# A change to a kernel

A Trainium2 kernel in raw Bass. Each change is traced through the code before it is run; then its result is given, and at the end why.

## The inputs

From the reference program:

~~~python
D_MODEL = 1024
BATCH = 1
SEQ = 512
DEPTH = 2
N_META = 16
HG_HEADS = 8
HG_KDIM = 128
HG_VDIM = 128
HG_WIDTH = HG_HEADS * HG_VDIM
HG_QK_WIDTH = HG_HEADS * HG_KDIM
CHUNK = 16
AT_HEADS = 8
AT_HEAD_DIM = 64
AT_WIDTH = AT_HEADS * 2 * AT_HEAD_DIM
MIX_WIDTH = HG_WIDTH + AT_WIDTH
Q_BLOCK = 128
ROPE_THETA = 10000.0
NORM_EPS = 1e-6
F_FLOOR = 1e-30
IN_COLS = (HG_QK_WIDTH, HG_QK_WIDTH, HG_QK_WIDTH, HG_WIDTH, HG_WIDTH,
           AT_WIDTH, AT_WIDTH, AT_WIDTH, AT_WIDTH)
IN_WIDTH = 9216
kernel_name = "hymba_hgrn2_diffattn_encoder"
_drawn_inputs = setup_inputs
def setup_inputs(seed: int = 0) -> dict:
    key = jax.random.key(seed)
    ks = jax.random.split(key, 10)
    f32 = jnp.float32
    return {
        "x": jax.random.normal(ks[0], (BATCH, SEQ, D_MODEL), f32),
        "meta_tokens": jax.random.normal(ks[1], (N_META, D_MODEL), f32),
        "norm_g": 1.0 + 0.02 * jax.random.normal(ks[2], (DEPTH, D_MODEL), f32),
        "w_in": jax.random.normal(ks[3], (DEPTH, D_MODEL, IN_WIDTH), f32) * D_MODEL ** -0.5,
        "hg_lb_logits": jax.random.normal(ks[4], (DEPTH, 2, HG_QK_WIDTH), f32),
        "hg_norm_g": 1.0 + 0.02 * jax.random.normal(ks[5], (DEPTH, HG_VDIM), f32),
        "diff_lambda": 0.1 * jax.random.normal(ks[6], (DEPTH, 4, AT_HEAD_DIM), f32),
        "diff_subln_g": 1.0 + 0.02 * jax.random.normal(ks[7], (DEPTH, 2 * AT_HEAD_DIM), f32),
        "w_out": jax.random.normal(ks[8], (DEPTH, MIX_WIDTH, D_MODEL), f32) * MIX_WIDTH ** -0.5,
        "final_norm_g": 1.0 + 0.02 * jax.random.normal(ks[9], (D_MODEL,), f32),
    }
def setup_inputs(seed=0):
    import zlib
    import numpy as np
    out = dict(_drawn_inputs(seed))
    spreads = {}
    factors = {'hg_norm_g': 4.737, 'diff_subln_g': 6.23, 'final_norm_g': 2.855}
    for name, (base, spread) in spreads.items():
        noise = np.random.default_rng([zlib.crc32(name.encode()), seed]).standard_normal(out[name].shape)
        drawn = base * np.exp(spread * noise) if base else spread * noise
        out[name] = jnp.asarray(drawn.astype(out[name].dtype))
    for name, factor in factors.items():
        out[name] = (out[name] * factor).astype(out[name].dtype)
    return out
~~~

## The kernel

This version passes the check below. Parts that the changes do not touch are left out, as marked.

~~~python
import math
from contextlib import ExitStack
import concourse.bass as bass
import numpy as np
from concourse import mybir
P = 128
DEPTH = 2
D_MODEL = 1024
N_META = 16
SEQ = 512
T = N_META + SEQ
HALF = T // 2
HG_HEADS = 8
AT_HEADS = 8
AT_HEAD_DIM = 64
HEADS = HG_HEADS + AT_HEADS
KT = D_MODEL // P
IN_TILES = 9216 // P
OUT_TILES = D_MODEL // P
NORM_EPS = 1e-6
F_FLOOR = 1e-30
ROPE_THETA = 10000.0
N_CHUNKS = SEQ // P
LEVELS = 8
META_LEVELS = 5
HG_TILES = ("zf", "zb", "q", "v", "g")
AT_TILES = ("aq", "ak", "av", "ag")
STAGE_USE = {"zf": 0, "zb": 1, "g": 2, "aq": 0, "ak": 1, "ag": 2}
TOTALS_AT = {}
_at = 0
for _m in (2, 4, 8, 16, 32, 64, 128):
    TOTALS_AT[_m] = _at
    _at += T // _m
TOTALS = _at
def layer_units():
    units = []
    for c in range(HEADS):
        units += [(what, c, i, c - 1) for i, what in enumerate(HG_TILES if c < HG_HEADS else AT_TILES)]
        if c == HG_HEADS + 1:
            units += [("outA", c, j, c - 1) for j in range(OUT_TILES)]
    return units + [("outB", HEADS, j, HEADS - 1) for j in range(OUT_TILES)]
UNITS = layer_units()
LAYER_UNITS = len(UNITS)
FIRST_UNIT = {c: next(i for i, u in enumerate(UNITS) if u[1] == c and u[0] != "outA") for c in range(HEADS)}
OUT_A_END = max(i for i, u in enumerate(UNITS) if u[0] == "outA") + 1
OUT_B = LAYER_UNITS - OUT_TILES
TURN_KEYS = LEVELS + 1
HG_STEPS = LEVELS + 5
AT_STEPS = 2 * 6 + 1
DECAY_STEP = TURN_KEYS + 1
HG_FEED = (2, 3, 3, 3, 3, 3, 4, 4, 3, 3, 3, 4, 2)
AT_FEED = (3, 3, 3, 2, 2, 3, 2, 3, 2, 3, 2, 2, 2)
EARLY_K = KT - 1
EARLY_FED = EARLY_K + 4
STACK_AFTER = {FIRST_UNIT[c] + (12 if c == HG_HEADS + 1 else 6): c - HG_HEADS for c in range(HG_HEADS, HEADS)}
def steps_of(c):
    return HG_STEPS if c < HG_HEADS else AT_STEPS
def mix_step(c):
    return HG_STEPS - 2 if c < HG_HEADS else 3
def stack_step(c):
    return HG_STEPS - 2 if c < HG_HEADS else 2 * 5 - 1
def share_fed(c, s):
    shares = HG_FEED if c < HG_HEADS else AT_FEED
    return sum(shares[:s + 1]) / sum(shares)
def fed_units(c):
    fed = [i for i, u in enumerate(UNITS) if u[3] == c]
    return fed[0], fed[-1] + 1
def pieces_by(c, s):
    if s < 0:
        return 0
    first, last = fed_units(c)
    pieces = EARLY_FED if c == HEADS - 1 else (last - first) * KT
    return round(share_fed(c, s) * pieces)
def units_after(c, s):
    first, _ = fed_units(c)
    if c == HEADS - 1:
        return range(0)
    return range(first + pieces_by(c, s - 2) // KT, first + pieces_by(c, s - 1) // KT)
def units_left(c):
    return units_after(c, steps_of(c)) if c >= 0 else ()
def units_followed(c, s):
    def spread_out(c):
        return c > HG_HEADS
    if c == HG_HEADS - 1:
        first = fed_units(c)[0]
        units = {TURN_KEYS: [first], TURN_KEYS + 1: [first + 1, first + 2]}.get(s, [])
    elif not spread_out(c):
        units = [*units_after(c, s)]
    elif s % 2 == 1:
        units = [*units_after(c, s - 2), *units_after(c, s - 1)]
    else:
        units = []
    if s == 1 and c > 0:
        end = steps_of(c - 1)
        late = [i for t in (end - 2, end - 1) for i in units_after(c - 1, t)] if spread_out(c - 1) else []
        units = [*late, *units_left(c - 1), *units]
    return units
def encoder_trunk(nc, x_t, w_units, norm_g, lb_logits, hg_gain, lambdas, at_gain, final_g,
                  level_masks, identity, rope, out_t):
    f32 = mybir.dt.float32
    f32r = mybir.dt.float32r
    i32 = mybir.dt.int32
    ALU = mybir.AluOpType
    ACT = mybir.ActivationFunctionType
    X = mybir.AxisListType.X
    N_RAW = 2
    N_CUT = 3
    ctx = ExitStack()
    with ctx:
        def sb(name, shape, dt=f32):
            return ctx.enter_context(nc.sbuf_tensor(name, shape, dt))
        def sem(name):
            return ctx.enter_context(nc.semaphore(name))
        h = sb("h", [P, KT, T])
        u_hi = sb("u_hi", [P, KT, T], f32r)
        u_lo = sb("u_lo", [P, KT, T], f32r)
        mix_hi = sb("mix_hi", [P, 8, T], f32r)
        mix_lo = sb("mix_lo", [P, 8, T], f32r)
        w_raw = sb("w_raw", [P, N_RAW, KT, P])
        w_hi = sb("w_hi", [P, N_CUT, KT, P], f32r)
        w_lo = sb("w_lo", [P, N_CUT, KT, P], f32r)
        masks = sb("masks", [P, LEVELS - 1, P], i32)
        ident = sb("ident", [P, P])
# ... lines 124 to 137 left out
        decay = sb("decay", [P, 4, T])
# ... lines 139 to 165 left out
        proj = [ctx.enter_context(nc.psum_tensor(f"proj{i}", [P, 2, 512], f32)) for i in range(2)]
        pair = ctx.enter_context(nc.psum_tensor("pair", [P, 2, 512], f32))
        main = ctx.enter_context(nc.psum_tensor("main", [P, 512], f32))
        meta = ctx.enter_context(nc.psum_tensor("meta", [P, 512], f32))
# ... lines 170 to 176 left out
        lo_cut = sem("lo_cut")
        unit_done = sem("unit_done")
        evacuated = [sem(f"evacuated{i}") for i in range(2)]
# ... lines 180 to 210 left out
        pv_read = sem("pv_read")
        h_sq = sem("h_sq")
        h_sq_added = sem("h_sq_added")
        h_sq_summed = sem("h_sq_summed")
        u_ready = sem("u_ready")
        u_hi_ready = sem("u_hi_ready")
        u_lo_ready = sem("u_lo_ready")
        out_ready = sem("out_ready")
        bounds_ready = sem("bounds_ready")
        k_scaled = sem("k_scaled")
        stack_hi = sem("stack_hi")
        stack_lo = sem("stack_lo")
        stacked = sem("stacked")
        lb_exp = sem("lb_exp")
        lb_max = sem("lb_max")
        act_step = sem("act_step")
        dve_step = sem("dve_step")
        halves = (slice(0, HALF), slice(HALF, T))
        comps = (slice(0, AT_HEAD_DIM), slice(AT_HEAD_DIM, P))
        both = slice(0, HALF)
        def chunk(c):
            return slice(N_META + c * P, N_META + (c + 1) * P)
        def evac_count(t):
            return t // 2 + 1
        def squares(j):
            return slice((j % N_CHUNKS) * P, (j % N_CHUNKS + 1) * P)
        def two(ap):
            return ap.rearrange("p (h n) -> p h n", h=2)
        def block_half(x, m, half):
            first = 0 if m < N_META else N_META
            return x[:, :, first:T].rearrange("p a (b h m) -> p a b h m", h=2, m=m)[:, :, :, half, :]
        def block_totals(a, m, half):
            n = (T if m <= N_META else SEQ) // m
            skip = 1 if m == N_META else 0
            src = gate_f[:, a, 0:T] if m == 1 else \
                totals[:, a, TOTALS_AT[m] + skip:TOTALS_AT[m] + n]
            return src.rearrange("p a (b h) -> p a b h", h=2)[:, :, :, half]
        def u_out(k):
            if k < 4:
                return decay[:, k, N_META:T]
            return qkk[:, (k - 4) // 2, (k - 4) % 2, N_META:T]
        block = ctx.enter_context(nc.Block())
        @block.sync
        def _(sp):
            def stack_other(a):
                sp.wait_ge(stack_hi, 4 * (a + 1))
                for comp, rows in enumerate(comps):
                    sp.dma_start(k_stack[comps[1 - comp], comp, :].bitcast(f32),
                                 k_stack[rows, comp, :].bitcast(f32)).then_inc(stacked, 16)
                sp.wait_ge(stack_lo, 4 * a + 2)
                for comp, rows in enumerate(comps):
                    sp.dma_start(q_stack[comps[1 - comp], comp, :].bitcast(f32), gate_f[rows, 2, :])\
                        .then_inc(stacked, 16)
            for k in range(KT):
                sp.dma_start(h[:, k, :], x_t[:, k, :]).then_inc(x_in[k], 16)
            sp.dma_start(g_in[:, :, :], norm_g).then_inc(gain_in, 16)
            for u in range(DEPTH * LAYER_UNITS):
                if u == N_RAW:
                    for dst, src in ((ident[:, :], identity), (lb[:, :, :], lb_logits), (g_hg[:, :], hg_gain),
                                     (g_at[:, :], at_gain), (g_final[:, :], final_g),
                                     (masks[:, :, :], level_masks), (cos_sin[:, :, :], rope),
                                     (lam_in[:, :, :, :], lambdas)):
                        sp.dma_start(dst, src).then_inc(consts_in, 16)
                if u >= N_RAW:
                    sp.wait_ge(lo_cut, u - N_RAW + 1)
                sp.dma_start(w_raw[:, u % N_RAW, :, :], w_units[u]).then_inc(raw_in[u % N_RAW], 16)
                if u % LAYER_UNITS in STACK_AFTER:
                    stack_other(u // LAYER_UNITS * AT_HEADS + STACK_AFTER[u % LAYER_UNITS])
            for k in range(KT):
                sp.wait_ge(out_ready, k + 1)
                sp.dma_start(out_t[k], u_out(k)).then_inc(out_stored, 16)
            sp.wait_ge(out_stored, 16 * KT)
        @block.gpsimd
        def _(pool):
            pool.memset(ones[:, :], 1.0).then_inc(ones_set, 1)
            pool.memset(eps_count[:, :], D_MODEL * NORM_EPS).then_inc(ones_set, 1)
            pool.memset(o_sums[:, :], 0.0).then_inc(ones_set, 1)
            pool.memset(minus_half[:, :], -0.5).then_inc(ones_set, 1)
            def cut_low(u):
                pool.wait_ge(hi_cut, u + 1)
                pool.tensor_tensor(w_lo[:, u % N_CUT, :, :], w_raw[:, u % N_RAW, :, :],
                                   w_hi[:, u % N_CUT, :, :].bitcast(f32), ALU.subtract)\
                    .then_inc(lo_cut, 1)
            def set_decay(l, c):
                g = l * HG_HEADS + c
                if g > 0:
                    pool.wait_ge(qk_ready, 10 * g)
                if c == 0:
                    pool.wait_ge(h_sq_added, (l + 1) * (KT - 1))
                pool.memset(decay[:, 1, :], 1.0).then_inc(decay_set, 1)
                pool.memset(decay[:, 3, :], 1.0).then_inc(decay_set, 1)
            def invert_rms(n):
                pool.wait_ge(sq_ready, n + 1)
                if n > 0:
                    pool.wait_ge(o_scaled, n)
                pool.tensor_scalar(o_inv[:, :], o_sums[:, :], P * NORM_EPS, None, ALU.add)\
                    .then_inc(pool_step, 1)
                pool.wait_ge(pool_step, n + 1)
                pool.tensor_tensor(o_inv[:, :], o_inv[:, :], minus_half[:, :], ALU.pow)\
                    .then_inc(o_inv_ready, 1)
            def cut_mixed(n):
                pool.wait_ge(mix_hi_ready, n + 1)
                pool.tensor_tensor(mix_lo[:, n % 8, :], mixed_t[:, :],
                                   mix_hi[:, n % 8, :].bitcast(f32), ALU.subtract)\
                    .then_inc(mix_lo_ready, 1)
            for u in range(N_CUT):
                cut_low(u)
            for l in range(DEPTH):
                base = l * LAYER_UNITS
                def follow(units):
                    for i in units:
                        if base + i + N_CUT < DEPTH * LAYER_UNITS:
                            cut_low(base + i + N_CUT)
                set_decay(l, 0)
                follow(range(len(HG_TILES)))
                for c in range(HEADS):
                    n = l * HEADS + c
                    for s in range(steps_of(c)):
                        if s == mix_step(c) and c > 0:
                            cut_mixed(n - 1)
                        if s == DECAY_STEP and c + 1 < HG_HEADS:
                            set_decay(l, c + 1)
                        follow(units_after(c, s))
                    invert_rms(n)
                    follow(units_left(c))
                cut_mixed(l * HEADS + HEADS - 1)
                follow(range(OUT_B, LAYER_UNITS))
        @block.scalar
        def _(act):
            own = [0]
            first_squares = [0]
            def step(ins):
                own[0] += 1
                ins.then_inc(act_step, 1)
                return own[0]
            def cut_high(u):
                act.wait_ge(raw_in[u % N_RAW], 16 * (u // N_RAW + 1))
                if u >= N_CUT:
                    act.wait_ge(unit_done, u - N_CUT + 1)
                act.activation(w_hi[:, u % N_CUT, :, :], w_raw[:, u % N_RAW, :, :], ACT.Copy)\
                    .then_inc(hi_cut, 1)
            def square_h(n, k):
                if n == 0:
                    act.wait_ge(x_in[k], 16)
                else:
                    t = (n - 1) * LAYER_UNITS + OUT_B + k
                    act.wait_ge(evacuated[t % 2], evac_count(t))
                if k >= 4:
                    act.wait_ge(h_sq_added, n * (KT - 1) + max(k - 4, 1))
                act.activation(decay[:, k % 4, :], h[:, k, :], ACT.Square).then_inc(h_sq, 1)
            def root(n):
                act.wait_ge(h_sq_summed, n + 1)
                act.activation(two(sq[:, :]), pair[:, :, both], ACT.Sqrt, bias=eps_count[:, :])\
                    .then_inc(root_ready, 1)
            def load_root_table():
                step(act.activation(warm[:, :], eps_count[:, :], ACT.Sqrt))
            def set_decay(l, c):
                g = l * HG_HEADS + c
                act.wait_ge(stage_read, 3 * (l * HEADS + c) + 2)
                if g > 0:
                    act.wait_ge(qk_ready, 10 * g)
                act.activation(decay[:, 0:4:2, :], gate_f[:, 0:2, :], ACT.Copy).then_inc(decay_set, 1)
                act.activation(gate_f[:, 2, :], gate_f[:, 0, :], ACT.Copy).then_inc(decay_set, 1)
            def cut_u(l):
                for k in range(KT):
                    act.wait_ge(u_ready, l * KT + k + 1)
                    act.activation(u_hi[:, k, :], qk_dec[:, (k % 4) // 2, k % 2, :], ACT.Copy)\
                        .then_inc(u_hi_ready, 1)
            def evacuate(l, i):
                what, c, j, _ = UNITS[i]
                t = l * LAYER_UNITS + i
                src = proj[t % 2][:, :, both]
                if what in ("outA", "outB"):
                    act.wait_ge(unit_done, t + 1)
                else:
                    act.wait_ge(unit_done, t + 1)
                    use = (l * HEADS + c) * 3 + STAGE_USE.get(what, 0)
                    if what in HG_TILES and l * HG_HEADS + c > 0:
                        act.wait_ge(k_scaled, 2 * (l * HG_HEADS + c))
                    if what not in ("q", "v", "av") and use >= 2:
                        act.wait_ge(stage_read, use - 1)
                    a, b = two(stage[:, use % 2, 0, :]), two(stage[:, use % 2, 1, :])
                    done = evacuated[t % 2]
                    if what in ("zf", "zb"):
                        d = 0 if what == "zf" else 1
                        row = d * HG_HEADS + c
                        if t == 0:
                            act.wait_ge(bounds_ready, 1)
                        step(act.activation(a, src, ACT.Sigmoid))
                        act.activation(b, src, ACT.Sigmoid, scale=-1.0).then_inc(done, 1)
                        act.wait_ge(done, evac_count(t))
                        act.activation(qkk[:, c % 2, 1 + d, :], stage[:, use % 2, 1, :], ACT.Copy,
                                       scale=one_minus_lb[:, l, row:row + 1]).then_inc(k_scaled, 1)
                    elif what == "q":
                        act.activation(two(qkk[:, c % 2, 0, :]), src, ACT.Copy).then_inc(done, 1)
                    elif what in ("v", "av"):
                        act.activation(two(v_t[:, :]), src, ACT.Copy).then_inc(done, 1)
                    elif what in ("g", "ag"):
                        if what == "g":
                            step(act.activation(a, src, ACT.Sigmoid))
                        else:
                            step(act.activation(a, src, ACT.Tanh, scale=0.5))
                        act.activation(b, src, ACT.Copy).then_inc(done, 1)
                    else:
                        act.activation(a, src, ACT.Copy,
                                       scale=AT_HEAD_DIM ** -0.5 if what == "aq" else 1.0)\
                            .then_inc(done, 1)
                if t + N_CUT < DEPTH * LAYER_UNITS:
                    cut_high(t + N_CUT)
            def copy_v(n):
                act.wait_ge(v_turned, n + 1)
                step(act.activation(v_main[:, :, :], main[:, :].rearrange("p (c n) -> p c n", c=4), ACT.Copy))
                act.activation(v_meta[:, :], meta[0:N_META, 0:P], ACT.Copy).then_inc(v_ready, 1)
            def scale_output(n):
                act.wait_ge(o_inv_ready, n + 1)
                for j in range(N_CHUNKS + 1):
                    rows = P if j < N_CHUNKS else N_META
                    ins = act.activation(o_rows[0:rows, j, :], o_rows[0:rows, j, :], ACT.Copy,
                                         scale=o_inv[0:rows, j:j + 1])
                    if j < N_CHUNKS:
                        step(ins)
                    else:
                        ins.then_inc(o_scaled, 1)
            def copy_diagonal(g):
                act.wait_ge(level_done, g * LEVELS + 1)
                act.activation(score[:, :, :], pair[:, 0, :].rearrange("p (c n) -> p c n", c=N_CHUNKS),
                               ACT.Copy).then_inc(level_read, 1)
# ... lines 438 to 514 left out
            def stack_high(l, c):
                a = l * AT_HEADS + c - HG_HEADS
                act.wait_ge(stage_read, 3 * (l * HEADS + c) + 2)
                for i, stack in enumerate((q_stack, k_stack)):
                    for comp, rows in enumerate(comps):
                        act.activation(stack[rows, comp, :], gate_f[rows, i, :], ACT.Copy)\
                            .then_inc(stack_hi, 1)
            def round_mixed(l, c):
                n = l * HEADS + c
                if c >= HG_HEADS:
                    act.wait_ge(unit_done, l * LAYER_UNITS + OUT_A_END)
                act.wait_ge(mixed, n + 1)
                act.activation(mix_hi[:, c % 8, :], mixed_t[:, :], ACT.Copy).then_inc(mix_hi_ready, 1)
            act.wait_ge(ones_set, 4)
            load_root_table()
            for k in range(KT):
                square_h(0, k)
            cut_high(0)
            root(0)
            for u in range(1, N_CUT):
                cut_high(u)
            for l in range(DEPTH):
# ... lines 537 to 542 left out
                for i in range(len(HG_TILES)):
                    evacuate(l, i)
                    if i == 2:
                        set_decay(l, 0)
                for c in range(HEADS):
                    for s in range(steps_of(c)):
                        (hgrn if c < HG_HEADS else attend)(l, c, s)
                        if s == stack_step(c) and HG_HEADS <= c + 1 < HEADS:
                            stack_high(l, c + 1)
                        if s == mix_step(c) and c > 0:
                            round_mixed(l, c - 1)
                        if s == DECAY_STEP and c + 1 < HG_HEADS:
                            set_decay(l, c + 1)
                        for i in [*(units_left(c - 1) if s == 0 else ()), *units_after(c, s)]:
                            evacuate(l, i)
                round_mixed(l, HEADS - 1)
                act.wait_ge(act_step, own[0])
                load_root_table()
                for i in range(OUT_B, LAYER_UNITS):
                    evacuate(l, i)
                    square_h(l + 1, i - OUT_B)
                root(l + 1)
        @block.vector
        def _(dve):
            own = [0]
            def step(ins):
                own[0] += 1
                ins.then_inc(dve_step, 1)
                return own[0]
            def after(w):
                dve.wait_ge(dve_step, w)
            def prepare_lower_bounds():
# ... lines 575 to 583 left out
                dve.tensor_reduce(lam_sum[:, :, :].rearrange("p a b -> p (a b)"), lam_prod[:, :, :],
                                  axis=X, op=ALU.add).then_inc(lb_max, 1)
                dve.wait_ge(lb_exp, 1)
                w = step(dve.tensor_tensor(lb_work[:, 2, :], lb_work[:, 0, :], lb_work[:, 1, :], ALU.add))
                after(w)
                w = step(dve.reciprocal(lb_work[:, 3, :], lb_work[:, 2, :]))
# ... lines 590 to 612 left out
                after(w)
            def add_squares(n, k):
                dve.wait_ge(h_sq, n * KT + k + 1)
                if k > 1:
                    dve.wait_ge(h_sq_added, n * (KT - 1) + k - 1)
                dve.tensor_tensor(sq[:, :], decay[:, 0, :] if k == 1 else sq[:, :], decay[:, k % 4, :],
                                  ALU.add).then_inc(h_sq_added, 1)
            def invert_roots(n):
                dve.wait_ge(root_ready, n + 1)
                after(step(dve.reciprocal(sq[:, :], sq[:, :])))
# ... lines 623 to 637 left out
            def norm_out():
                invert_roots(DEPTH)
                for k in range(KT):
                    dve.scalar_tensor_tensor(u_out(k), h[:, k, N_META:T], g_final[:, k:k + 1],
                                             sq[:, N_META:T], ALU.mult, ALU.mult).then_inc(out_ready, 1)
            def follow(l, i):
                what, c, j, _ = UNITS[i]
                t = l * LAYER_UNITS + i
                n = l * HEADS + c
                if what in ("outA", "outB"):
                    dve.wait_ge(unit_done, t + 1)
                    dve.tensor_tensor(two(h[:, j, :]), two(h[:, j, :]), proj[t % 2][:, :, both], ALU.add)\
                        .then_inc(evacuated[t % 2], 1)
                    return
                if what in ("q", "v", "av"):
                    return
                use = n * 3 + STAGE_USE[what]
                dve.wait_ge(evacuated[t % 2], evac_count(t))
                if use:
                    dve.wait_ge(stage_read, use)
                a, b = stage[:, use % 2, 0, :], stage[:, use % 2, 1, :]
                if what in ("zf", "zb"):
                    d = 0 if what == "zf" else 1
                    row = d * HG_HEADS + c
                    oml = one_minus_lb[:, l, row:row + 1]
                    w = step(dve.tensor_scalar(a, a, oml, lb[:, l, row:row + 1], ALU.mult, ALU.add))
                    after(w)
                    dve.tensor_scalar(gate_f[:, d, :], a, F_FLOOR, None, ALU.max)\
                        .then_inc(stage_read, 1)
                elif what == "g":
                    dve.tensor_tensor(gates[:, c % 2, :], a, b, ALU.mult).then_inc(stage_read, 1)
                elif what == "ag":
                    dve.scalar_tensor_tensor(gates[:, c % 2, :], a, 1.0, b, ALU.add, ALU.mult)\
                        .then_inc(stage_read, 1)
                else:
                    d = 0 if what == "aq" else 1
                    w = step(dve.stream_shuffle(b, a, [r ^ 1 for r in range(32)]))
                    after(w)
                    step(dve.tensor_tensor(a, a, cos_sin[:, 0, :], ALU.mult))
                    w = step(dve.tensor_tensor(b, b, cos_sin[:, 1, :], ALU.mult))
                    after(w)
                    if c > HG_HEADS:
                        dve.wait_ge(stack_lo, 4 * (l * AT_HEADS + c - HG_HEADS))
                    dve.tensor_tensor(gate_f[:, d, :], a, b, ALU.add).then_inc(stage_read, 1)
            def stack_low(a):
                for i, stack in enumerate((q_stack, k_stack)):
                    for comp, rows in enumerate(comps):
                        dve.wait_ge(stack_hi, 4 * a + 2 * i + comp + 1)
                        low = gate_f[rows, 2, :] if i == 0 else k_low[rows, :]
                        dve.tensor_tensor(low, gate_f[rows, i, :], stack[rows, comp, :].bitcast(f32),
                                           ALU.subtract).then_inc(stack_lo, 1)
            def copy_level(g, lv):
                dve.wait_ge(level_done, g * LEVELS + lv + 1)
                src = pair[:, lv % 2, :].rearrange("p (c n) -> p c n", c=N_CHUNKS)
                dve.wait_ge(level_read, g * LEVELS + lv)
                mask = masks[:, lv - 1, :].unsqueeze(1).to_broadcast([P, N_CHUNKS, P])
                dve.copy_predicated(score[:, :, :], mask, src).then_inc(level_read, 1)
# ... lines 695 to 706 left out
            def level_products(g, c, lv, copied=None):
# ... lines 708 to 720 left out
                dve.tensor_tensor(block_half(dst, m, 0), block_half(qkk_c[:, 0:2, :], m, 0),
                                  block_half(decay[:, 2:4, :], m, 0), ALU.mult).then_inc(qk_ready, 1)
                if copied is not None:
                    copy_level(g, copied)
# ... lines 725 to 732 left out
                def spread(a, half):
                    t = block_totals(a, m, half)
                    return t.unsqueeze(3).to_broadcast([P, 2, n_pairs, m])
# ... lines 736 to 738 left out
                last_decay["first"] = step(dve.tensor_tensor(firsts, firsts, spread(slice(1, 3), 1), ALU.mult))
            def chain_back(g):
                dve.wait_ge(kv_done, 2 * g + 1)
                w = step(dve.tensor_copy(state_b[:, 3, :], pair[:, 0, 3 * P:4 * P]))
                at = TOTALS_AT[P]
                for j in (2, 1, 0):
                    after(w)
                    w = step(dve.scalar_tensor_tensor(state_b[:, j, :], state_b[:, j + 1, :],
                                                      totals[:, 1, at + j:at + j + 1],
                                                      pair[:, 0, j * P:(j + 1) * P], ALU.mult, ALU.add))
# ... lines 749 to 761 left out
            def scale_output(n):
                dve.wait_ge(o_inv_ready, n + 1)
                rows = o_rows[:, 0:N_CHUNKS, :]
                step(dve.tensor_tensor(rows, rows, o_inv[:, 0:N_CHUNKS].unsqueeze(2)
                                       .to_broadcast([P, N_CHUNKS, P]), ALU.mult))
                rows = o_rows[0:N_META, N_CHUNKS, :]
                dve.tensor_scalar(rows, rows, o_inv[0:N_META, N_CHUNKS:N_CHUNKS + 1], None, ALU.mult)\
                    .then_inc(o_scaled, 1)
            def gate_main(l, c):
                n = l * HEADS + c
                gain = g_hg[:, l:l + 1] if c < HG_HEADS else g_at[:, l:l + 1]
                dve.wait_ge(o_turned, 2 * n + 1)
                dve.wait_ge(stage_read, 3 * n + 3)
                if n > 0:
                    dve.wait_ge(mix_lo_ready, n)
                step(dve.scalar_tensor_tensor(mixed_t[:, N_META:T], main[:, :], gain,
                                              gates[:, c % 2, N_META:T], ALU.mult, ALU.mult))
            def gate_meta(l, c):
                gain = g_hg[:, l:l + 1] if c < HG_HEADS else g_at[:, l:l + 1]
                dve.wait_ge(o_turned, 2 * (l * HEADS + c) + 2)
                dve.scalar_tensor_tensor(mixed_t[:, 0:N_META], meta[:, 0:N_META], gain,
                                         gates[:, c % 2, 0:N_META], ALU.mult, ALU.mult).then_inc(mixed, 1)
            def hgrn(l, c, s):
                n, g = l * HEADS + c, l * HG_HEADS + c
                if s == 0:
                    dve.wait_ge(k_scaled, 2 * (g + 1))
                    dve.tensor_tensor(qk_dec[:, 0, 1, :], qkk[:, c % 2, 1, :], qkk[:, c % 2, 2, :],
                                      ALU.add).then_inc(qk_ready, 1)
                elif s < LEVELS:
                    level_products(g, c, s, copied=s - 2 if s >= META_LEVELS else None)
# ... lines 792 to 813 left out
            def row_max(a, i, comp):
                rows = P if i < 4 else N_META
                dve.wait_ge(s_done, a * 10 + 2 * i + comp + 1)
                dve.tensor_reduce(neg_max[0:rows, i % 2, comp:comp + 1], pair[0:rows, :, both],
                                  axis=mybir.AxisListType.XY, op=ALU.max, negate=True)\
                    .then_inc(max_ready, 1)
            def attend(l, c, s):
# ... lines 821 to 829 left out
                if comp == 0 and 1 <= i < 6:
# ... lines 831 to 840 left out
                    after(w)
                    e0, e1 = decay[r, 2 * (j % 2), :], decay[r, 2 * (j % 2) + 1, :]
                    dve.scalar_tensor_tensor(qk_dec[r, j % 2, 0, :], e1, row_inv[r, j % 2, 1:2], e0,
                                             ALU.mult, ALU.add).then_inc(p_ready, 1)
            for k in range(1, KT):
                add_squares(0, k)
            dve.wait_ge(gain_in, 16)
            for k in range(KT):
                dve.wait_ge(x_in[k], 16)
            after(step(dve.tensor_scalar(g_in[:, :, :], g_in[:, :, :], math.sqrt(D_MODEL), None, ALU.mult)))
            for l in range(DEPTH):
                norm_u(l)
                if l == 0:
                    prepare_lower_bounds()
                for i in range(len(HG_TILES) - 1):
                    follow(l, i)
                for c in range(HEADS):
                    for s in range(steps_of(c)):
                        (hgrn if c < HG_HEADS else attend)(l, c, s)
                        if c == 0 and s == 1:
                            follow(l, len(HG_TILES) - 1)
                        if s == stack_step(c) + 1 and HG_HEADS <= c + 1 < HEADS:
                            stack_low(l * AT_HEADS + c + 1 - HG_HEADS)
                        for i in units_followed(c, s):
                            follow(l, i)
                scale_output(l * HEADS + HEADS - 1)
                gate_main(l, HEADS - 1)
                gate_meta(l, HEADS - 1)
                for k in range(KT):
                    follow(l, OUT_B + k)
                    if k > 1:
                        add_squares(l + 1, k - 1)
                add_squares(l + 1, KT - 1)
            norm_out()
        @block.tensor
        def _(pe):
            def piece(l, i, k):
                what, c, j, _ = UNITS[i]
                t = l * LAYER_UNITS + i
                if k == 0:
                    pe.wait_ge(lo_cut, t + 1)
                    if t >= 2:
                        pe.wait_ge(evacuated[t % 2], evac_count(t - 2))
                    if what == "outA":
                        pe.wait_ge(mix_lo_ready, l * HEADS + HG_HEADS)
                if i == OUT_B:
                    pe.wait_ge(mix_lo_ready, l * HEADS + HG_HEADS + k + 1)
                if i == 0:
                    pe.wait_ge(u_lo_ready, l * KT + k + 1)
                hi, lo = (mix_hi, mix_lo) if what in ("outA", "outB") else (u_hi, u_lo)
                wh, wl = w_hi[:, t % N_CUT, k, :], w_lo[:, t % N_CUT, k, :]
                for w, x, p in ((wh, hi, 0), (wh, lo, 1), (wl, hi, 2)):
                    for n, cols_n in enumerate(halves):
                        ins = pe.matmul(proj[t % 2][:, n, both], w, x[:, k, cols_n],
                                        start=(k == 0 and p == 0), stop=(k == KT - 1 and p == 2))
                if k == KT - 1:
                    ins.then_inc(unit_done, 1)
            def feed(l, c, s):
                first, _ = fed_units(c)
                in_unit = EARLY_K if c == HEADS - 1 else KT
                for q in range(pieces_by(c, s - 1), pieces_by(c, s)):
                    piece(l, first + q // in_unit, q % in_unit)
            def sum_squares(n):
                if n == 0:
                    pe.wait_ge(ones_set, 4)
                pe.wait_ge(h_sq_added, (n + 1) * (KT - 1))
                for b, cols_n in enumerate(halves):
                    ins = pe.matmul(pair[:, b, both], ones[:, :], sq[:, cols_n], start=True, stop=True)
                ins.then_inc(h_sq_summed, 1)
            def turn_v(l, c):
                if l == 0 and c == 0:
                    pe.wait_ge(consts_in, 16 * 8)
                t = l * LAYER_UNITS + FIRST_UNIT[c] + (3 if c < HG_HEADS else 2)
                pe.wait_ge(evacuated[t % 2], evac_count(t))
                if l * HEADS + c > 0:
                    pe.wait_ge(o_taken, l * HEADS + c)
# ... lines 917 to 919 left out
            def level(g, c, lv):
# ... lines 921 to 928 left out
                for j in range(N_CHUNKS):
                    ins = pe.matmul(pair[:, lv % 2, j * P:(j + 1) * P], k[:, chunk(j)], q[:, chunk(j)],
                                    start=True, stop=True)
                ins.then_inc(level_done, 1)
            def turn_main(n):
                pe.wait_ge(o_scaled, n + 1)
                for j in range(N_CHUNKS):
                    ins = pe.transpose(main[:, j * P:(j + 1) * P], o_rows[:, j, :], ident[:, :])
                ins.then_inc(o_turned, 1)
            def turn_meta(n):
                pe.transpose(meta[:, 0:N_META], o_rows[0:N_META, N_CHUNKS, :], ident[0:N_META, 0:N_META])\
                    .then_inc(o_turned, 1)
# ... lines 941 to 998 left out
            def attend(l, c, s):
# ... lines 1000 to 1024 left out
                if comp == 0 and 2 <= i < 7:
# ... lines 1026 to 1031 left out
                    pe.matmul(meta[0:rows, 0:P], cols[0:N_META, 4, 0:rows], v_meta[:, :],
                              start=False, stop=True).then_inc(pv_done, 1)
                if comp == 1 and 1 <= i < 6:
                    j = i - 1
                    rows = P if j < 4 else N_META
# ... lines 1037 to 1046 left out
            sum_squares(0)
            for l in range(DEPTH):
                for i in range(len(HG_TILES)):
                    for k in range(KT):
                        piece(l, i, k)
                for c in range(HEADS):
                    for s in range(steps_of(c)):
                        (hgrn if c < HG_HEADS else attend)(l, c, s)
                        feed(l, c, s)
                for k in range(EARLY_FED - EARLY_K, EARLY_K):
                    piece(l, OUT_B + 1, k)
                pe.wait_ge(o_taken, (l + 1) * HEADS)
                turn_main(l * HEADS + HEADS - 1)
                turn_meta(l * HEADS + HEADS - 1)
                for j in range(OUT_TILES):
                    for k in range(EARLY_K if j < 2 else 0, KT):
                        piece(l, OUT_B + j, k)
                sum_squares(l + 1)
def packed_weights(w_in, w_out):
    units = np.empty((DEPTH * LAYER_UNITS, P, KT, P), w_in.dtype)
    turn = np.arange(P).reshape(2, 2, 32).transpose(0, 2, 1).reshape(P)
    group = {"q": 0, "zf": 1, "zb": 2, "v": 3, "g": 4, "aq": 5, "ak": 6, "av": 7, "ag": 8}
    for l in range(DEPTH):
        for i, (what, c, j, _) in enumerate(UNITS):
            if what in ("outA", "outB"):
                rows = slice(0, D_MODEL) if what == "outA" else slice(D_MODEL, 2 * D_MODEL)
                tile = w_out[l][rows, j * P:(j + 1) * P]
            else:
                at = group[what] * D_MODEL + (c % HG_HEADS) * P
                tile = w_in[l][:, at:at + P]
                if what in ("aq", "ak"):
                    tile = tile[:, turn]
            units[l * LAYER_UNITS + i] = tile.reshape(KT, P, P).transpose(1, 0, 2)
    return units
def constants():
    s, t = np.meshgrid(np.arange(P), np.arange(P), indexing="ij")
# ... lines 1083 to 1089 left out
    row = np.arange(P)
    pair = (row % AT_HEAD_DIM) // 2
    rope[:, 0] = np.cos(ang)[pair]
    rope[:, 1] = np.sin(ang)[pair] * np.where(row % 2 == 0, -1.0, 1.0)[:, None]
    return masks, np.eye(P, dtype=np.float32), rope
def kernel(x, meta_tokens, norm_g, w_in, hg_lb_logits, hg_norm_g, diff_lambda, diff_subln_g,
           w_out, final_norm_g):
    import concourse.bacc as bacc
    from concourse.bass_utils import run_bass_kernel_spmd
    x, meta_tokens, norm_g, w_in, w_out = (np.asarray(a) for a in (x, meta_tokens, norm_g, w_in, w_out))
    hg_lb_logits, hg_norm_g, diff_lambda, diff_subln_g, final_norm_g = (
        np.asarray(a) for a in (hg_lb_logits, hg_norm_g, diff_lambda, diff_subln_g, final_norm_g))
# ... lines 1102 to 1119 left out
    args = [nc.dram_tensor(k, v.shape, mybir.dt.from_np(v.dtype), kind="ExternalInput").ap()
            for k, v in arrays.items()]
    out = nc.dram_tensor("out_t", (KT, P, SEQ), mybir.dt.float32, kind="ExternalOutput").ap()
# ... lines 1123 to 1126 left out
~~~

## The check

Each version is built for the chip and then run in the instruction-level simulator with its race detector on. The run must end, and the outputs must be finite and agree with the reference within bounds. A version can fail by a data race, a semaphore race, a deadlock, NaN or inf, wrong values, a read of memory that it has not written, or a refusal by the build. The simulator fills memory that was never written with NaN and refuses most reads of bytes that still belong to an earlier tile. The race detector takes semaphore waits and drains, with what follows from them, as order. Queue order serves between TensorE's matmuls and transposes, except in the row-tile case below; on another engine it does not order a compute instruction's write after an earlier compute instruction's read, whatever the distance. It also counts as data races, when nothing orders them, two engines on one PSUM bank and 32-partition quadrant, reads included; two matmuls from different row tiles of one tiling mode into one bank and quadrant; and two Pool instructions in which different Q7 cores both read or both write the same 16 partitions, the cores being counted from each operand's start partition. A wait on an engine's compute instruction covers its earlier compute instructions. Most reads of SBUF or PSUM bytes last written under another tensor's name are refused, padding included.

## Change 1, to the kernel above

~~~diff
--- before.py
+++ after.py
@@ -32,26 +32,33 @@
     TOTALS_AT[_m] = _at
     _at += T // _m
 TOTALS = _at
+EARLY_TILES = 4
+EARLY_K = KT - 1
 def layer_units():
     units = []
     for c in range(HEADS):
         units += [(what, c, i, c - 1) for i, what in enumerate(HG_TILES if c < HG_HEADS else AT_TILES)]
         if c == HG_HEADS + 1:
             units += [("outA", c, j, c - 1) for j in range(OUT_TILES)]
-    return units + [("outB", HEADS, j, HEADS - 1) for j in range(OUT_TILES)]
+    units += [("outB", HEADS, j, HEADS - 1) for j in range(EARLY_TILES)]
+    units += [("outB", HEADS, j, HEADS) for j in range(EARLY_TILES, EARLY_TILES + 2)]
+    units += [("outC", HEADS, 0, HEADS)]
+    return units + [("outB", HEADS, j, HEADS) for j in range(EARLY_TILES + 2, OUT_TILES)]
 UNITS = layer_units()
 LAYER_UNITS = len(UNITS)
 FIRST_UNIT = {c: next(i for i, u in enumerate(UNITS) if u[1] == c and u[0] != "outA") for c in range(HEADS)}
 OUT_A_END = max(i for i, u in enumerate(UNITS) if u[0] == "outA") + 1
-OUT_B = LAYER_UNITS - OUT_TILES
+OUT_B = UNITS.index(("outB", HEADS, 0, HEADS - 1))
+OUT_LATE = OUT_B + EARLY_TILES
+OUT_C = OUT_LATE + 2
+TILE_ORDER = (EARLY_TILES, EARLY_TILES + 1, *range(EARLY_TILES), *range(EARLY_TILES + 2, OUT_TILES))
 TURN_KEYS = LEVELS + 1
 HG_STEPS = LEVELS + 5
 AT_STEPS = 2 * 6 + 1
 DECAY_STEP = TURN_KEYS + 1
 HG_FEED = (2, 3, 3, 3, 3, 3, 4, 4, 3, 3, 3, 4, 2)
 AT_FEED = (3, 3, 3, 2, 2, 3, 2, 3, 2, 3, 2, 2, 2)
-EARLY_K = KT - 1
-EARLY_FED = EARLY_K + 4
+LAST_FEED = (2, 2, 1, 1, 3, 3, 3, 3, 2, 3, 2, 2, 1)
 STACK_AFTER = {FIRST_UNIT[c] + (12 if c == HG_HEADS + 1 else 6): c - HG_HEADS for c in range(HG_HEADS, HEADS)}
 def steps_of(c):
     return HG_STEPS if c < HG_HEADS else AT_STEPS
@@ -60,41 +67,44 @@
 def stack_step(c):
     return HG_STEPS - 2 if c < HG_HEADS else 2 * 5 - 1
 def share_fed(c, s):
-    shares = HG_FEED if c < HG_HEADS else AT_FEED
+    shares = HG_FEED if c < HG_HEADS else AT_FEED if c < HEADS - 1 else LAST_FEED
     return sum(shares[:s + 1]) / sum(shares)
 def fed_units(c):
     fed = [i for i, u in enumerate(UNITS) if u[3] == c]
     return fed[0], fed[-1] + 1
+def pieces_per_unit(c):
+    return EARLY_K if c == HEADS - 1 else KT
 def pieces_by(c, s):
     if s < 0:
         return 0
     first, last = fed_units(c)
-    pieces = EARLY_FED if c == HEADS - 1 else (last - first) * KT
+    pieces = (last - first) * pieces_per_unit(c)
     return round(share_fed(c, s) * pieces)
 def units_after(c, s):
     first, _ = fed_units(c)
-    if c == HEADS - 1:
-        return range(0)
-    return range(first + pieces_by(c, s - 2) // KT, first + pieces_by(c, s - 1) // KT)
+    n = pieces_per_unit(c)
+    return range(first + pieces_by(c, s - 2) // n, first + pieces_by(c, s - 1) // n)
+def unit_of(tile):
+    return next(i for i, u in enumerate(UNITS) if u[0] == "outB" and u[2] == tile)
 def units_left(c):
     return units_after(c, steps_of(c)) if c >= 0 else ()
 def units_followed(c, s):
-    def spread_out(c):
-        return c > HG_HEADS
     if c == HG_HEADS - 1:
         first = fed_units(c)[0]
         units = {TURN_KEYS: [first], TURN_KEYS + 1: [first + 1, first + 2]}.get(s, [])
-    elif not spread_out(c):
+    elif c <= HG_HEADS:
         units = [*units_after(c, s)]
     elif s % 2 == 1:
         units = [*units_after(c, s - 2), *units_after(c, s - 1)]
     else:
         units = []
     if s == 1 and c > 0:
-        end = steps_of(c - 1)
-        late = [i for t in (end - 2, end - 1) for i in units_after(c - 1, t)] if spread_out(c - 1) else []
-        units = [*late, *units_left(c - 1), *units]
+        units = [*units_not_followed(c - 1), *units]
     return units
+def units_not_followed(c):
+    end = steps_of(c)
+    late = [i for t in (end - 2, end - 1) for i in units_after(c, t)] if c > HG_HEADS else []
+    return [*late, *units_left(c)]
 def encoder_trunk(nc, x_t, w_units, norm_g, lb_logits, hg_gain, lambdas, at_gain, final_g,
                   level_masks, identity, rope, out_t):
     f32 = mybir.dt.float32
@@ -217,6 +227,8 @@
         u_lo_ready = sem("u_lo_ready")
         out_ready = sem("out_ready")
         bounds_ready = sem("bounds_ready")
+        last_done = sem("last_done")
+        last_added = sem("last_added")
         k_scaled = sem("k_scaled")
         stack_hi = sem("stack_hi")
         stack_lo = sem("stack_lo")
@@ -232,6 +244,8 @@
             return slice(N_META + c * P, N_META + (c + 1) * P)
         def evac_count(t):
             return t // 2 + 1
+        def last_out(l, j):
+            return pair if j % 2 == 0 else proj[(l * LAYER_UNITS + OUT_C) % 2]
         def squares(j):
             return slice((j % N_CHUNKS) * P, (j % N_CHUNKS + 1) * P)
         def two(ap):
@@ -334,7 +348,7 @@
                     invert_rms(n)
                     follow(units_left(c))
                 cut_mixed(l * HEADS + HEADS - 1)
-                follow(range(OUT_B, LAYER_UNITS))
+                follow(range(OUT_LATE, LAYER_UNITS))
         @block.scalar
         def _(act):
             own = [0]
@@ -350,14 +364,19 @@
                 act.activation(w_hi[:, u % N_CUT, :, :], w_raw[:, u % N_RAW, :, :], ACT.Copy)\
                     .then_inc(hi_cut, 1)
             def square_h(n, k):
+                tile = k
                 if n == 0:
                     act.wait_ge(x_in[k], 16)
                 else:
-                    t = (n - 1) * LAYER_UNITS + OUT_B + k
-                    act.wait_ge(evacuated[t % 2], evac_count(t))
+                    l, tile = n - 1, TILE_ORDER[k]
+                    if tile < EARLY_TILES - 1:
+                        act.wait_ge(last_added, l * (EARLY_TILES - 1) + tile + 1)
+                    else:
+                        t = l * LAYER_UNITS + (OUT_C if tile == EARLY_TILES - 1 else unit_of(tile))
+                        act.wait_ge(evacuated[t % 2], evac_count(t))
                 if k >= 4:
                     act.wait_ge(h_sq_added, n * (KT - 1) + max(k - 4, 1))
-                act.activation(decay[:, k % 4, :], h[:, k, :], ACT.Square).then_inc(h_sq, 1)
+                act.activation(decay[:, k % 4, :], h[:, tile, :], ACT.Square).then_inc(h_sq, 1)
             def root(n):
                 act.wait_ge(h_sq_summed, n + 1)
                 act.activation(two(sq[:, :]), pair[:, :, both], ACT.Sqrt, bias=eps_count[:, :])\
@@ -380,7 +399,7 @@
                 what, c, j, _ = UNITS[i]
                 t = l * LAYER_UNITS + i
                 src = proj[t % 2][:, :, both]
-                if what in ("outA", "outB"):
+                if what in ("outA", "outB", "outC"):
                     act.wait_ge(unit_done, t + 1)
                 else:
                     act.wait_ge(unit_done, t + 1)
@@ -555,12 +574,20 @@
                             set_decay(l, c + 1)
                         for i in [*(units_left(c - 1) if s == 0 else ()), *units_after(c, s)]:
                             evacuate(l, i)
+                for i in units_left(HEADS - 1):
+                    evacuate(l, i)
                 round_mixed(l, HEADS - 1)
                 act.wait_ge(act_step, own[0])
                 load_root_table()
-                for i in range(OUT_B, LAYER_UNITS):
-                    evacuate(l, i)
-                    square_h(l + 1, i - OUT_B)
+                k = 0
+                for i in range(OUT_LATE, LAYER_UNITS):
+                    if i != OUT_C:
+                        evacuate(l, i)
+                    for _ in range(EARLY_TILES if i == OUT_C else 1):
+                        square_h(l + 1, k)
+                        k += 1
+                    if i == OUT_C:
+                        evacuate(l, i)
                 root(l + 1)
         @block.vector
         def _(dve):
@@ -650,6 +677,19 @@
                         .then_inc(evacuated[t % 2], 1)
                     return
                 if what in ("q", "v", "av"):
+                    return
+                if what == "outC":
+                    for tile in range(EARLY_TILES):
+                        first = l * LAYER_UNITS + unit_of(tile)
+                        dve.wait_ge(evacuated[first % 2], evac_count(first))
+                        if tile < EARLY_TILES - 1:
+                            dve.wait_ge(last_done, l * (EARLY_TILES - 1) + tile + 1)
+                        else:
+                            dve.wait_ge(unit_done, t + 1)
+                        dve.tensor_tensor(two(h[:, tile, :]), two(h[:, tile, :]),
+                                          last_out(l, tile)[:, :, both], ALU.add)\
+                            .then_inc(last_added if tile < EARLY_TILES - 1 else evacuated[t % 2], 1)
+                        add_squares(l + 1, TILE_ORDER.index(tile) - 1)
                     return
                 use = n * 3 + STAGE_USE[what]
                 dve.wait_ge(evacuated[t % 2], evac_count(t))
@@ -864,12 +904,14 @@
                         for i in units_followed(c, s):
                             follow(l, i)
                 scale_output(l * HEADS + HEADS - 1)
+                for i in units_not_followed(HEADS - 1):
+                    follow(l, i)
                 gate_main(l, HEADS - 1)
                 gate_meta(l, HEADS - 1)
-                for k in range(KT):
-                    follow(l, OUT_B + k)
-                    if k > 1:
-                        add_squares(l + 1, k - 1)
+                for i in range(OUT_LATE, LAYER_UNITS):
+                    follow(l, i)
+                    if i > OUT_C:
+                        add_squares(l + 1, TILE_ORDER.index(UNITS[i][2]) - 1)
                 add_squares(l + 1, KT - 1)
             norm_out()
         @block.tensor
@@ -883,8 +925,9 @@
                         pe.wait_ge(evacuated[t % 2], evac_count(t - 2))
                     if what == "outA":
                         pe.wait_ge(mix_lo_ready, l * HEADS + HG_HEADS)
-                if i == OUT_B:
+                if i == OUT_B or (i == OUT_LATE and k == EARLY_K):
                     pe.wait_ge(mix_lo_ready, l * HEADS + HG_HEADS + k + 1)
+                last_k = (EARLY_K if OUT_B <= i < OUT_LATE else KT) - 1
                 if i == 0:
                     pe.wait_ge(u_lo_ready, l * KT + k + 1)
                 hi, lo = (mix_hi, mix_lo) if what in ("outA", "outB") else (u_hi, u_lo)
@@ -892,12 +935,26 @@
                 for w, x, p in ((wh, hi, 0), (wh, lo, 1), (wl, hi, 2)):
                     for n, cols_n in enumerate(halves):
                         ins = pe.matmul(proj[t % 2][:, n, both], w, x[:, k, cols_n],
-                                        start=(k == 0 and p == 0), stop=(k == KT - 1 and p == 2))
-                if k == KT - 1:
+                                        start=(k == 0 and p == 0), stop=(k == last_k and p == 2))
+                if k == last_k:
                     ins.then_inc(unit_done, 1)
+            def last_piece(l, tile):
+                t = l * LAYER_UNITS + OUT_C
+                if tile == 0:
+                    pe.wait_ge(lo_cut, t + 1)
+                elif tile == 1:
+                    pe.wait_ge(evacuated[t % 2], evac_count(t - 2))
+                else:
+                    pe.wait_ge(last_added, l * (EARLY_TILES - 1) + tile - 1)
+                wh, wl = w_hi[:, t % N_CUT, tile, :], w_lo[:, t % N_CUT, tile, :]
+                for w, x, p in ((wh, mix_hi, 0), (wh, mix_lo, 1), (wl, mix_hi, 2)):
+                    for n, cols_n in enumerate(halves):
+                        ins = pe.matmul(last_out(l, tile)[:, n, both], w, x[:, EARLY_K, cols_n],
+                                        start=(p == 0), stop=(p == 2))
+                ins.then_inc(last_done if tile < EARLY_TILES - 1 else unit_done, 1)
             def feed(l, c, s):
                 first, _ = fed_units(c)
-                in_unit = EARLY_K if c == HEADS - 1 else KT
+                in_unit = pieces_per_unit(c)
                 for q in range(pieces_by(c, s - 1), pieces_by(c, s)):
                     piece(l, first + q // in_unit, q % in_unit)
             def sum_squares(n):
@@ -1053,14 +1110,26 @@
                     for s in range(steps_of(c)):
                         (hgrn if c < HG_HEADS else attend)(l, c, s)
                         feed(l, c, s)
-                for k in range(EARLY_FED - EARLY_K, EARLY_K):
-                    piece(l, OUT_B + 1, k)
+                for k in range(EARLY_K - 2):
+                    piece(l, OUT_LATE, k)
                 pe.wait_ge(o_taken, (l + 1) * HEADS)
                 turn_main(l * HEADS + HEADS - 1)
                 turn_meta(l * HEADS + HEADS - 1)
-                for j in range(OUT_TILES):
-                    for k in range(EARLY_K if j < 2 else 0, KT):
-                        piece(l, OUT_B + j, k)
+                for k in range(EARLY_K - 2, EARLY_K):
+                    piece(l, OUT_LATE, k)
+                for k in range(EARLY_K):
+                    piece(l, OUT_LATE + 1, k)
+                piece(l, OUT_LATE, EARLY_K)
+                piece(l, OUT_LATE + 1, EARLY_K)
+                last_piece(l, 0)
+                last_piece(l, 1)
+                for i in range(OUT_C + 1, LAYER_UNITS):
+                    for k in range(KT):
+                        if i == OUT_C + 1 and k == KT // 2:
+                            last_piece(l, 2)
+                        if i == OUT_C + 1 and k == EARLY_K:
+                            last_piece(l, 3)
+                        piece(l, i, k)
                 sum_squares(l + 1)
 def packed_weights(w_in, w_out):
     units = np.empty((DEPTH * LAYER_UNITS, P, KT, P), w_in.dtype)
@@ -1068,7 +1137,9 @@
     group = {"q": 0, "zf": 1, "zb": 2, "v": 3, "g": 4, "aq": 5, "ak": 6, "av": 7, "ag": 8}
     for l in range(DEPTH):
         for i, (what, c, j, _) in enumerate(UNITS):
-            if what in ("outA", "outB"):
+            if what == "outC":
+                tile = w_out[l][-P:].reshape(P, KT, P).transpose(1, 0, 2).reshape(D_MODEL, P)
+            elif what in ("outA", "outB"):
                 rows = slice(0, D_MODEL) if what == "outA" else slice(D_MODEL, 2 * D_MODEL)
                 tile = w_out[l][rows, j * P:(j + 1) * P]
             else:
~~~

### Trace

1. Hunks in order.
 - Unit list: 4 early outB units, 2 late, one `outC`, 2 more late. New names `OUT_LATE`, `OUT_C`, `TILE_ORDER`, `LAST_FEED`.
 - Feed helpers: `pieces_per_unit`, `units_after` for the last head, `unit_of`, `units_not_followed`.
 - Semaphores `last_done`, `last_added`; `last_out` picks `pair` or a `proj` buffer.
 - Pool: final `follow` starts at `OUT_LATE`.
 - ACT: `square_h` uses a tile order; `evacuate` takes outC; the tail loop changes.
 - DVE: outC branch, early follows, new tail.
 - PE: waits in `piece`, `last_k`, `last_piece`, tail order.
 - `packed_weights`: the outC tile.

2. Numbers. Heads give 40 + 32 units and outA gives 8, so `OUT_B` = 80, `OUT_LATE` = 84, `OUT_C` = 86, `LAYER_UNITS` = 89. The odd length flips parity in layer 1. Do counts survive? `evac_count(t)` is t//2+1 on the global t, and each of `raw_in`, `w_hi` and `proj` indexes with global t as well. They survive.

3. outC weights. `w_out[l][-P:]` is [128, 1024]; reshaped to (128, 8, 128), transposed and flattened, then packed to [p, tile, col]. `last_piece` reads `w_hi[:, t % N_CUT, tile, :]` against `x[:, EARLY_K, cols_n]`, the last head's rows. The early units stop at k = 6, so each contribution occurs once. The values are right.

4. Tail PSUM. `last_piece(0)` writes `pair` after `o_taken >= (l+1)*16`. Tile 2 waits `last_added >= 3l+1` (tile 0 read), and tile 3 waits `3l+2` (tile 1 read). Tile 1 in `proj` waits `evac_count(t - 2)`, unit 84. Unit 87 uses the other `proj`. `sum_squares` waits for all seven adds, behind DVE's read of tile 2. These accesses are ordered as far as the lines show; the last attention reads of `pair` lie in left-out lines.

5. Squares. The order 4,5,0,1,2,3,6,7 gives `add_squares` k = 1,2,3,4 inside outC, then 5, 6 and 7. ACT's k = 4 waits for add 1, k = 5 for add 1, k = 6 for add 2, which match the slots `k % 4`. For tile 3, ACT waits on `evacuated` of unit 86, which DVE raises after `unit_done` 87 (layer 0), raised by `last_piece(3)` before unit 87's last piece. ACT cut weights for 87 and 88 at units 84 and 85, so no circle arises there.

6. `unit_done` order: 80..83 at k = 6, then 84, 85, then tile 3 for 86, then 87, 88. Sequential. `last_done` is raised by PE only and `last_added` by DVE only.

7. Early feed, last head. `LAST_FEED` sums to 28 = 4*7, so `pieces_by(15, s)` is 2,4,5,6,9,12,15,18,20,23,25,27,28 for s = 0..12. Piece q = 6 (unit 80, k = 6) goes at s = 4 and wants head 14's `mix_lo_ready`. Pool and ACT handle that head at `mix_step` 3, so PE step 4 lies no earlier. The DVE gating step is left out.

8. When do the `proj` buffers come free? For outB, ACT's `evacuate` only waits; `evacuated` is raised by DVE in `follow`. `units_after(15, s)`: s = 5 gives range(80+6//7, 80+9//7) = [80]; s = 7 gives 12//7 = 1 to 15//7 = 2, [81]; s = 10 gives [82]; unit 83 is left over.

9. DVE's follow steps. `units_followed(15, s)` for c > 8 acts on odd s with `units_after(c, s - 2)` and `units_after(c, s - 1)`. At s = 5 that is steps 3 and 4: nothing. At s = 7 it is steps 5 and 6: [80]. At s = 9: [81]. At s = 11: [82]. Unit 83 comes after `scale_output`.

10. PE's demand. Step 6 feeds q = 12, 13, 14. q = 14 is unit 80 + 14//7 = 82, k = 0. That piece executes `pe.wait_ge(evacuated[t % 2], evac_count(t - 2))`, in layer 0 `evacuated[0] >= 41`, which is unit 80's increment. So PE in step 6 halts until DVE reaches the end of its step 7.

11. Can DVE finish step 7 with PE held in step 6? DVE's loop calls `attend(l, c, s)` before `follow`. `row_max` waits `s_done >= a*10 + 2*i + comp + 1`, one count per step in the first ten. Step 7 is i = 3, comp = 1: count 8 of the head. If PE raises it in its own step 7, after `feed(l, c, 6)`, the circle closes: PE waits for DVE step 7, DVE waits for PE step 7. The call of `row_max` and PE's score issue are left out. The printed schedule points to same-step issue: DVE forms p at `comp == 0 and 1 <= i < 6`, PE turns it at comp 1 of the same i, and the value products follow at i-2. `pair[0:rows, :, both]` takes both banks for one score, leaving no second score buffer.

12. Cross-check with outA in head 8, 96 pieces. outA 0 finishes in PE step 5 and DVE follows it at step 6; the unit two later starts at q = 48, PE step 6. outA 2 is followed at 8 and its successor starts in step 8. There PE step s depends on DVE step s at most. The old last head fed only 11 pieces in two units, whose predecessors ACT had evacuated, so PE never waited for a delayed DVE follow there.

13. Unit 83, q = 21, is fed at PE step 9 and needs unit 81, followed at DVE step 9: the same step, which is satisfiable. Unit 84 starts after the loop and needs 82, followed at step 11. Only unit 82 looks one step ahead.

14. Could another engine raise `evacuated[0]` to 41? ACT raised unit 78's count of 40 during head 14, and its outB branch raises nothing. No other increment exists, so the hold at unit 82 stands.

15. Weighing. Tail banks, weights and square counts close. The one fault is the wait at unit 82, k = 0: it needs a DVE follow placed after DVE's step 7, while PE has not entered step 7. It depends on no timing, only on `row_max` for step 7 needing PE's step 7, which is inferred from partly left-out lines. The forecast is a hang in layer 0, last head.

Verdict before the run: it deadlocks (chance of passing: 20 in 100).

### Result

The version deadlocked.

~~~text
DeadlockException: Deadlock detected!
simulate(): machine quiescent with 36 timeline(s) still parked — deadlock:
  core 0 I-13867: parked on SemWait { wait: SyncWait { sync_type: semaphore, id: 117, ant_name: Some("evacuated0"), wait_mode: sem_ge_imm, wait_value: Some(41), wait_reg: None }, receive_overhead_ns: 29 }
  core 0 I-2557: parked on SemWait { wait: SyncWait { sync_type: semaphore, id: 144, ant_name: Some("max_ready"), wait_mode: sem_ge_imm, wait_value: Some(78), wait_reg: None }, receive_overhead_ns: 8 }
[cut]
~~~

## Trying a fix

Steps 10 and 11 found it: `evacuated0` 41 is unit 80's count, which unit 82 awaits; `max_ready` 78 is 7*10 + 8, the last head's step 7. The message is cut. Following the last head's units without the odd-step delay supplies that count at step 5.

~~~diff
--- before.py
+++ after.py
@@ -93,5 +93,5 @@
         first = fed_units(c)[0]
         units = {TURN_KEYS: [first], TURN_KEYS + 1: [first + 1, first + 2]}.get(s, [])
-    elif c <= HG_HEADS:
+    elif c <= HG_HEADS or c == HEADS - 1:
         units = [*units_after(c, s)]
     elif s % 2 == 1:
@@ -104,5 +104,5 @@
 def units_not_followed(c):
     end = steps_of(c)
-    late = [i for t in (end - 2, end - 1) for i in units_after(c, t)] if c > HG_HEADS else []
+    late = [i for t in (end - 2, end - 1) for i in units_after(c, t)] if HG_HEADS < c < HEADS - 1 else []
     return [*late, *units_left(c)]
 def encoder_trunk(nc, x_t, w_units, norm_g, lb_logits, hg_gain, lambdas, at_gain, final_g,
~~~

DVE now follows units 80, 81 and 82 at steps 5, 7 and 10; PE finishes them at steps 4, 6 and 8. Unit 82 needs unit 80 at step 6, and unit 83 needs unit 81 at step 9, so neither wait looks ahead. Unit 83 is still followed once, after the loop. The risk is a fault in the tail, never reached before, where left-out lines could hide a race on `pair`. Chance of passing: 85 in 100.

The patched version passed the check.

The run confirms that the hang is gone and the tail runs; the patched version was not run on a chip. The patch cures the fault, giving up only the odd-step delay of the last head's adds. The forecast errs: `pieces_by(15, 8)` is 20, so PE finishes unit 82 (q = 20) in step 9, not 8; its follow at step 10 still comes later. The `late` edit alters no list here and was not tested alone. `LAST_FEED` is another place, delaying unit 82's first piece to step 7; that was not run.

## Why change 1 failed

The rule: each queue is in order, and no wait may need an increment that sits behind it, in its own queue or through the waits of other queues. Before the change, the last head fed no outB unit that had to wait for Vector's add of another. A chip would hang too (not run); the Trainium skill's page on debugging hangs names unsatisfiable waits as a cause.

The trace in hindsight. The forecast before the first run was right. Steps 8 to 11 decided it, and they hold when recounted. Step 11 rested on left-out lines for where `row_max` is called and where Tensor raises `s_done`; the parked wait on `max_ready` supports that reading, though the printed part of the message names no engine and shows no wait on `s_done`. The mixed-row wait of step 7 did not stop Tensor, since it got on to unit 82. The tail accesses to `pair` in step 4 were not reached in the failing run; the patched version keeps those tail lines and passed the check.

To carry over. When more units are fed through a few buffers inside a loop, list for each unit the step that starts the next unit in its buffer and the step that frees the buffer. The freeing must not sit behind a wait for anything that the feeder issues only after its own wait for that buffer.
